# A change to a kernel

A Trainium2 kernel in Tile. Each change is traced through the code before it is run; then its result is given, and at the end why.

## The inputs

From the reference program:

~~~python
D_MODEL = 1024
BATCH = 1
SEQ = 512
DEPTH = 1
N_MEM = 256
HG_HEADS = 4
HG_DK = 128
HG_DV = 128
ML_HEADS = 4
ML_DK = 128
ML_DV = 128
D_HG = HG_HEADS * HG_DV
D_ML = ML_HEADS * ML_DV
D_MIX = D_HG + D_ML
CHUNK = 64
ML_CONV = 4
FFN_CONV = 3
D_FF = 2816
CA_HEADS = 4
CA_DH = D_MODEL // CA_HEADS
ALPHA = (2.0 * DEPTH) ** 0.25
BETA = (8.0 * DEPTH) ** -0.25
LN_EPS = 1e-5
NEG_BIG = -1e30
IN_SIZES = (HG_HEADS * HG_DK, HG_HEADS * HG_DK, D_HG, D_HG,
            ML_HEADS * ML_DK, ML_HEADS * ML_DK, D_ML, D_ML, ML_HEADS, ML_HEADS)
IN_SPLITS = tuple(int(c) for c in np.cumsum(IN_SIZES)[:-1])
D_IN = int(sum(IN_SIZES))
FG_START = int(sum(IN_SIZES[:-1]))
kernel_name = 'hybrid_hgrn2_mlstm_deepnorm'
_first_inputs = setup_inputs
_narrow_inputs = setup_inputs
~~~

The reference program's inputs, by name, type and shape:

~~~text
x: float32 [1, 512, 1024]
mem: float32 [1, 256, 1024]
w_in: float32 [1, 1024, 4104]
b_in: float32 [1, 4104]
hg_lb_logits: float32 [2, 512]
hg_norm_w: float32 [1, 512]
ml_conv_w: float32 [1, 4, 1024]
ml_conv_b: float32 [1, 1024]
ml_norm_w: float32 [1, 512]
w_out: float32 [1, 1024, 1024]
ln1_g: float32 [1, 1024]
ln1_b: float32 [1, 1024]
ca_wq: float32 [1, 1024, 1024]
ca_wkv: float32 [1, 1024, 2048]
ca_wo: float32 [1, 1024, 1024]
ln2_g: float32 [1, 1024]
ln2_b: float32 [1, 1024]
ffn_w_up: float32 [1, 1024, 5632]
ffn_conv_w: float32 [1, 3, 5632]
ffn_conv_b: float32 [1, 5632]
ffn_w_down: float32 [1, 2816, 1024]
ln3_g: float32 [1, 1024]
ln3_b: float32 [1, 1024]
~~~

## The kernel

This version passes the check below.

~~~python
from contextlib import ExitStack
import numpy as np
import concourse.bass as bass
import concourse.tile as tile
from concourse import mybir
from concourse.masks import make_identity
from concourse._compat import with_exitstack
F32 = mybir.dt.float32
F32R = mybir.dt.float32r
I32 = mybir.dt.int32
AF = mybir.ActivationFunctionType
OP = mybir.AluOpType
AX = mybir.AxisListType
PSUM = bass.MemoryType.PSUM
P = 128
S = 512
NB = S // P
D = 1024
KT = D // P
NMEM = 256
DFF = 2816
NPAIR = DFF // P
CH = 64
NCH = S // CH
ALPHA = 2.0 ** 0.25
EPS = 1e-5
QSCALE = P ** -0.5
CSCALE = 256 ** -0.5
WARM = 7
HEAD = ((0, 1), (1, 1), (2, 2), (4, 2), (6, 2))
CONST_PAD, WP_PAD, SM_PAD = 40, 64, 16
HQ, HF, HI, HG, MQ, MK, MV, MO, MI, MF = (0, 512, 1024, 1536, 2048, 2560, 3072, 3584, 4096, 4100)
@with_exitstack
def hybrid_block_kernel(
    ctx: ExitStack,
    tc: tile.TileContext,
    x: bass.AP,
    x_t: bass.AP,
    mem_t: bass.AP,
    cols_in: bass.AP,
    w_in: bass.AP,
    b_in: bass.AP,
    hg_norm_w: bass.AP,
    ml_norm_w: bass.AP,
    w_out: bass.AP,
    ln1_g: bass.AP,
    ln1_b: bass.AP,
    ca_wq: bass.AP,
    ca_wkv: bass.AP,
    ca_wo: bass.AP,
    ln2_g: bass.AP,
    ln2_b: bass.AP,
    ffn_w_up: bass.AP,
    ffn_w_down: bass.AP,
    ln3_g: bass.AP,
    ln3_b: bass.AP,
    out: bass.AP,
):
    nc = tc.nc
    V, A, T, G = nc.vector, nc.scalar, nc.tensor, nc.gpsimd
    const = ctx.enter_context(tc.tile_pool(name="const", bufs=1))
    wp = ctx.enter_context(tc.tile_pool(name="wp", bufs=1))
    xp = ctx.enter_context(tc.tile_pool(name="xp", bufs=1))
    sm = ctx.enter_context(tc.tile_pool(name="sm", bufs=1))
    pm = ctx.enter_context(tc.tile_pool(name="pm", bufs=1, space=PSUM))
    dp = ctx.enter_context(tc.tile_pool(name="dp", bufs=1, space=bass.MemoryType.DRAM))
    def mm_bank():
        return pm.tile([P, 512], F32, name="mm", tag="mm", bufs=5)
    def mx_bank():
        return pm.tile([P, 512], F32, name="mx", tag="mx", bufs=3)
    def X8(dt, name):
        return xp.tile([P, 2048], dt, name=name, tag="X", bufs=10)
    def small(n, name, bufs=4):
        return sm.tile([P, n], F32, name=name, tag=name, bufs=bufs)
    wp.tile([P, WP_PAD], F32, name="wp_pad")
    sm.tile([P, SM_PAD], F32, name="sm_pad")
    def bcast(row, n):
        return bass.AP(tensor=row.tensor, offset=row.offset, ap=[[0, P], [1, n]])
    c3 = lambda t: t.rearrange("p (c t) -> p c t", t=CH)
    b3 = lambda t: t.rearrange("p (b t) -> p b t", t=P)
    def f32(t):
        return t.bitcast(F32)
    w_in0 = w_in[0]
    xraw, raw0 = [], []
    for j, (k0, n) in enumerate(HEAD):
        xr = wp.tile([P, 2048], F32, name="raw", tag="raw", bufs=3)
        xraw.append(xr.rearrange("p (a c) -> p a c", a=4))
        raw0.append(xraw[-1][:, 2:4, :])
        for dst, src in ((raw0[-1], w_in0[:, HI:HI + 512]), (xraw[-1], x_t)):
            nc.sync.dma_start(dst[:, 0:n, :], src[k0 * P:(k0 + n) * P, :].rearrange("(k p) c -> p k c", p=P))
    def load_raw(src_list, shape):
        r = wp.tile([P, 2048], F32, name="raw", tag="raw", bufs=3)
        a, c = shape
        rv = r.rearrange("p (a c) -> p a c", a=a)
        for dst, src in src_list(rv):
            nc.sync.dma_start(dst, src)
        return rv
    def split(src, shape):
        h = wp.tile([P, 1024], F32R, name="wh", tag="wh", bufs=4)
        l = wp.tile([P, 1024], F32R, name="wl", tag="wl", bufs=4)
        a, c = shape
        hv = h.rearrange("p (a c) -> p a c", a=a)
        lv = l.rearrange("p (a c) -> p a c", a=a)
        A.copy(hv, src)
        V.tensor_sub(lv, src, f32(hv))
        return hv, lv
    def slab_units(w, c0, nk):
        k, per = 0, 4
        while k < nk:
            n = min(4, nk - k)
            raw = load_raw(
                lambda rv, k=k, n=n: [(rv[:, j:min(j + per, n), :],
                                       w[(k + j) * P:(k + min(j + per, n)) * P, c0:c0 + 512]
                                       .rearrange("(k p) c -> p k c", p=P)) for j in range(0, n, per)],
                (4, 512))
            for u in range(0, n, 2):
                h, l = split(raw[:, u:u + 2, :], (2, 512))
                yield k + u, 2, h, l
            k += n
    def col_units(w, c0, n):
        for j in range(0, n, 2):
            raw = load_raw(
                lambda rv, j=j: [(rv, w[:, c0 + j * P:c0 + (j + 2) * P]
                                  .rearrange("(k p) c -> p k c", p=P))], (8, 256))
            for i in range(2):
                h, l = split(raw[:, :, i * P:(i + 1) * P], (8, P))
                yield j + i, h, l
    def mm3(ps, ah, al, bh, bl, first, last):
        T.matmul(ps, ah, bh, start=first, stop=False, skip_group_check=True)
        T.matmul(ps, ah, bl, start=False, stop=False, skip_group_check=True)
        T.matmul(ps, al, bh, start=False, stop=last, skip_group_check=True)
    def slab(xh, xl, w, c0, nk, evict, blocks=NB, late=0, mid=None, mid_k=4, halves=False):
        ps = [mm_bank() for _ in range(blocks)]
        held = []
        cuts = [[(ps[b], slice(0, 512))] for b in range(blocks)]
        if halves:
            cuts[-1] = [(ps[-1][:, 0:256], slice(0, 256)), (mm_bank()[:, 0:256], slice(256, 512))]
        def run(b, u, part=None):
            k0, n, h, l = u
            for pb, cs in cuts[b] if part is None else [cuts[b][part]]:
                for i in range(n):
                    k = k0 + i
                    mm3(pb, xh(k, b), xl(k, b), h[:, i, cs], l[:, i, cs], k == 0, k == nk - 1)
        for u in slab_units(w, c0, nk):
            k0, n, h, l = u
            if mid and k0 == mid_k:
                mid()
            if nk - k0 > 2 * late:
                for b in range(blocks):
                    run(b, u)
            else:
                held.append(u)
        if held:
            after = None
            for b in range(blocks):
                for part, (pb, cs) in enumerate(cuts[b]):
                    for u in held:
                        run(b, u, part)
                    if after:
                        after()
                    after = evict(b, pb, cs) if halves else evict(b, pb)
            return after
        else:
            for b in range(blocks):
                evict(b, ps[b])
    def col_tile(ps, h, l, xh, xl):
        for k in range(KT):
            mm3(ps, h[:, k, :], l[:, k, :], xh(k), xl(k), k == 0, k == KT - 1)
    ident = const.tile([P, P], F32, name="ident")
    make_identity(nc, ident)
    warm = const.tile([P, P], F32, name="warm")
    V.memset(warm, 0.0)
    wps = mx_bank()
    for _ in range(WARM):
        T.matmul(wps[:, 0:P], warm, warm, start=True, stop=True)
    neghalf = const.tile([P, 4], F32, name="neghalf")
    G.memset(neghalf, -0.5)
    cols = const.tile([P, 256], F32, name="cols")
    const.tile([P, CONST_PAD], F32, name="const_pad")
    q1 = tc.tile_pool(name="q1", bufs=1)
    q1p = q1.__enter__()
    BIN, MCW, MCB, LBL, FCW, FCB = 0, 32, 64, 72, 80, 80 + 132
    col = lambda i: cols[:, i:i + 1]
    cmask = q1p.tile([P, NB, P], I32, name="cmask")
    G.memset(cmask, 1)
    for b in range(NB):
        G.affine_select(cmask[:, b, :], cmask[:, b, :], pattern=[[1, P]], compare_op=OP.is_ge, fill=0,
                        base=0, channel_multiplier=-1)
    rmask = q1p.tile([P, S], F32, name="rmask")
    V.memset(rmask, 1.0)
    V.memset(rmask.rearrange("p (c t) -> p c t", t=CH)[:, :, 0:1], 0.0)
    attn_sb = [q1p.tile([P, NB, P], F32, name=f"attn{i}") for i in range(2)]
    for t in attn_sb:
        G.memset(t, 0.0)
    def bin_bcast(c0):
        t = q1p.tile([P, 512], F32, name="binb", tag="binb", bufs=2)
        nc.sync.dma_start(t, bcast(b_in[0, c0:c0 + 512], 512))
        return t
    def split_evict(ps, h, l):
        A.copy(h, ps)
        V.tensor_sub(l, ps, f32(h))
    def transpose_block(src, b, hs, ls, mid=None):
        for j in range(2):
            ps = mx_bank()
            for i in range(4):
                k = 4 * j + i
                T.transpose(ps[:, i * P:(i + 1) * P], src[:, k * P:(k + 1) * P], ident)
            split_evict(ps.rearrange("p (k t) -> p k t", k=4),
                        hs[j].rearrange("p (k t) -> p k t", k=4)[:, :, b * P:(b + 1) * P],
                        ls[j].rearrange("p (k t) -> p k t", k=4)[:, :, b * P:(b + 1) * P])
            if mid and j == 0:
                mid()
    def kslice(ts_, k, c0=0, n=S):
        o = (k % 4) * 512 + c0
        return ts_[k // 4][:, o:o + n]
    xTh = [X8(F32R, "xTh") for _ in range(2)]
    xTl = [X8(F32R, "xTl") for _ in range(2)]
    tok = lambda ts_: (lambda k, b: kslice(ts_, k, b * P, P))
    feat = lambda ts_: (lambda k: kslice(ts_, k))
    def tt(name):
        return q1p.tile([P, 512], F32, name=name, tag="T", bufs=20)
    binb = q1p.tile([P, 512], F32, name="binb", tag="binb", bufs=2)
    hv = X8(F32, "hv").rearrange("p (b c) -> p b c", b=NB)
    ps = [mm_bank() for _ in range(NB)]
    with tc.manual_schedule(engines={mybir.EngineType.PE, mybir.EngineType.Activation, mybir.EngineType.DVE}):
        for (k0, n), xr, wr in zip(HEAD, xraw, raw0):
            h = wp.tile([P, 1024], F32R, name="wh", tag="wh", bufs=4).rearrange("p (a c) -> p a c", a=2)
            l = wp.tile([P, 1024], F32R, name="wl", tag="wl", bufs=4).rearrange("p (a c) -> p a c", a=2)
            xk = lambda ts_: ts_[k0 // 4].rearrange("p (a c) -> p a c", a=4)[:, k0 % 4:k0 % 4 + n, :]
            A.copy(h[:, 0:n, :], wr[:, 0:n, :])
            V.tensor_copy(xk(xTh), xr[:, 0:n, :])
            V.tensor_sub(l[:, 0:n, :], wr[:, 0:n, :], f32(h[:, 0:n, :]))
            V.tensor_sub(xk(xTl), xr[:, 0:n, :], f32(xk(xTh)))
            for b in range(NB):
                for i in range(n):
                    k = k0 + i
                    mm3(ps[b], kslice(xTh, k, b * P, P), kslice(xTl, k, b * P, P), h[:, i, :], l[:, i, :],
                        k == 0, k == KT - 1)
    nc.sync.dma_start(binb, bcast(b_in[0, HI:HI + 512], 512))
    for b in range(NB):
        V.tensor_add(hv[:, b, :], ps[b], binb)
    nc.sync.dma_start(cols, cols_in)
    hnw = q1p.tile([P, 512], F32, name="hnw")
    nc.sync.dma_start(hnw, bcast(hg_norm_w, 512))
    mnw = q1p.tile([P, 512], F32, name="mnw")
    nc.sync.dma_start(mnw, bcast(ml_norm_w, 512))
    nbin = const.tile([P, 32], F32, name="nbin")
    V.tensor_scalar(nbin, cols[:, 0:32], -1.0, None, op0=OP.mult)
    l0, l1 = cols[:, LBL:LBL + 4], cols[:, LBL + 4:LBL + 8]
    lbm = small(4, "lbm", 1)
    V.tensor_tensor(lbm, l0, l1, op=OP.max)
    le = small(8, "le", 1)
    V.tensor_sub(le[:, 0:4], l0, lbm)
    V.tensor_sub(le[:, 4:8], l1, lbm)
    A.activation(le, le, AF.Exp)
    ls = small(4, "ls", 1)
    V.tensor_add(ls, le[:, 0:4], le[:, 4:8])
    lr = small(4, "lr", 1)
    V.reciprocal(lr, ls)
    lb = const.tile([P, 4], F32, name="lb")
    oml = const.tile([P, 4], F32, name="oml")
    V.tensor_mul(lb, le[:, 0:4], lr)
    V.tensor_scalar(oml, lb, -1.0, 1.0, op0=OP.mult, op1=OP.add)
    wif = wp.tile([P, KT, 8], F32, name="wif")
    nc.sync.dma_start(wif, w_in0[:, MI:MI + 8].rearrange("(k p) c -> p k c", p=P))
    wifh = wp.tile([P, 1024], F32R, name="wh", tag="wh", bufs=4).rearrange("p (k c) -> p k c", k=KT)
    G.memset(f32(wifh), 0.0)
    for j in range(2):
        src = wif[:, :, 4 * j:4 * j + 4]
        o, o2 = slice(32 * j, 32 * j + 4), slice(64 + 32 * j, 68 + 32 * j)
        A.copy(wifh[:, :, o], src)
        V.tensor_sub(wifh[:, :, o2], src, f32(wifh[:, :, o]))
    bif = q1p.tile([64, 128], F32, name="bif")[:, 0:1]
    nc.sync.dma_start(bif[0:4, :], b_in[0, MI:MI + 4].rearrange("(p o) -> p o", o=1))
    nc.sync.dma_start(bif[32:36, :], b_in[0, MF:MF + 4].rearrange("(p o) -> p o", o=1))
    ps = mm_bank()
    for k in range(KT):
        T.matmul(ps, wifh[:, k, :], kslice(xTh, k), start=(k == 0), stop=False)
        T.matmul(ps, wifh[:, k, :], kslice(xTl, k), start=False, stop=(k == KT - 1))
    row = lambda name: tt(name)[0:4, :]
    z, e = row("z"), row("e")
    V.tensor_scalar(z, ps[32:36, :], bif[32:36, :], None, op0=OP.add)
    V.tensor_tensor(z, z, ps[96:100, :], op=OP.add)
    V.tensor_scalar(e, z, -1.0, None, op0=OP.mult)
    V.tensor_tensor(e, e, z, op=OP.min)
    A.activation(e, e, AF.Exp)
    A.activation(e, e, AF.Ln, bias=1.0)
    V.tensor_scalar(z, z, 0.0, None, op0=OP.min)
    V.tensor_sub(z, z, e)
    bl = row("bl")
    one4 = tt("one4")[0:4, :]
    V.memset(one4, 1.0)
    V.memset(b3(one4)[:, :, 0:1], 0.0)
    V.tensor_tensor_scan(bl, one4, z, 0.0, op0=OP.mult, op1=OP.add)
    ae = tt("ae")
    V.memset(ae, 0.0)
    V.scalar_tensor_tensor(ae[0:4, :], ps[0:4, :], bif[0:4, :], bl, op0=OP.add, op1=OP.subtract)
    V.tensor_tensor(ae[0:4, :], ae[0:4, :], ps[64:68, :], op=OP.add)
    V.memset(one4, 0.0)
    for b in range(1, NB):
        V.tensor_copy(one4[:, b * P:b * P + 1], bl[:, b * P - 1:b * P])
    mrow = z
    V.tensor_tensor_scan(mrow, one4, ae[0:4, :], -1e30, op0=OP.add, op1=OP.max)
    rall = q1p.tile([P, 1280], F32, name="wt", tag="wt", bufs=2)[0:4, :]
    OFF = (0, 512, 896, 1152)
    LEN = (512, 384, 256, 128)
    for j in reversed(range(NB)):
        V.tensor_scalar(rall[:, OFF[j]:OFF[j] + P], mrow[:, j * P:(j + 1) * P], -1.0, None, op0=OP.mult)
        if j < NB - 1:
            V.tensor_scalar(rall[:, OFF[j] + P:OFF[j] + LEN[j]], rall[:, OFF[j + 1]:OFF[j + 1] + LEN[j + 1]],
                            bl[:, (j + 1) * P - 1:(j + 1) * P], None, op0=OP.add)
    V.tensor_add(e, bl, mrow)
    A.activation(ae[32:36, :], e, AF.Exp, scale=-1.0)
    scr = dp.tile([4, 1280], F32, name="scr")
    A.dma_start(scr, rall)
    ps = mx_bank()
    for b in range(NB):
        T.transpose(ps[:, b * 36:(b + 1) * 36], ae[0:36, b * P:(b + 1) * P], ident[0:36, 0:36])
    aec = q1p.tile([P, NB, 36], F32, name="aec")
    V.tensor_copy(aec.rearrange("p b c -> p (b c)"), ps[:, 0:NB * 36])
    lfs, kins = {}, {}
    for i, h, l in col_units(w_in0, HF, 4):
        ps = mm_bank()
        col_tile(ps, h, l, feat(xTh), feat(xTl))
        lf, kin = tt("lf"), tt("kin")
        A.activation(lf, ps, AF.Sigmoid, bias=col(BIN + 4 + i))
        A.activation(kin, ps, AF.Sigmoid, bias=nbin[:, 4 + i:5 + i], scale=-1.0)
        V.tensor_scalar(kin, kin, oml[:, i:i + 1], None, op0=OP.mult)
        lfs[i], kins[i] = lf, kin
    qs = {}
    for i, h, l in col_units(w_in0, HQ, 4):
        ps = mm_bank()
        col_tile(ps, h, l, feat(xTh), feat(xTl))
        q = tt("q")
        A.activation(q, ps, AF.Sigmoid, bias=col(BIN + i))
        V.scalar_tensor_tensor(q, ps, col(BIN + i), q, op0=OP.add, op1=OP.mult)
        qs[i] = q
    hgb = bin_bcast(HG)
    hgate = X8(F32, "hgate").rearrange("p (b c) -> p b c", b=NB)
    def hg_evict(b, ps):
        u = tt("hgu")
        V.tensor_add(u, ps, hgb)
        A.activation(hgate[:, b, :], u, AF.Sigmoid)
        V.tensor_mul(u, u, hnw)
        V.tensor_mul(hgate[:, b, :], hgate[:, b, :], u)
    slab(tok(xTh), tok(xTl), w_in0, HG, KT, hg_evict)
    yTh = [X8(F32R, "yTh") for _ in range(2)]
    yTl = [X8(F32R, "yTl") for _ in range(2)]
    def y_transposes(y, head):
        ps = mx_bank()
        for b in range(NB):
            T.transpose(ps[:, b * P:(b + 1) * P], y[:, b * P:(b + 1) * P], ident)
        split_evict(ps, kslice(yTh, head), kslice(yTl, head))
    def rstd_of(out_, var, n):
        V.tensor_scalar(out_, var, EPS, None, op0=OP.add)
        G.tensor_tensor(out_, out_, neghalf[:, 0:n], op=OP.pow)
    def hgrn_head(hd):
        lf, kin, q = lfs[hd], kins[hd], qs[hd]
        hc = slice(hd * P, (hd + 1) * P)
        A.activation(lf, lf, AF.Ln, bias=lb[:, hd:hd + 1], scale=oml[:, hd:hd + 1])
        bb = tt("bb")
        V.tensor_tensor_scan(bb, rmask, lf, 0.0, op0=OP.mult, op1=OP.add)
        bc = c3(bb)
        ee = X8(F32, "ee")
        d1, e2, e3, e4 = (ee[:, j * 512:(j + 1) * 512] for j in range(4))
        V.tensor_sub(c3(d1), bc, bc[:, :, CH // 2 - 1:CH // 2].to_broadcast([P, NCH, CH]))
        V.tensor_sub(c3(e4), bc[:, :, CH - 1:CH].to_broadcast([P, NCH, CH]), bc)
        A.activation(e2, d1, AF.Exp, scale=-1.0)
        A.activation(d1, d1, AF.Exp)
        A.activation(e4, e4, AF.Exp)
        A.activation(e3, bb, AF.Exp)
        V.tensor_mul(d1, d1, q)
        V.tensor_mul(e2, e2, kin)
        eo = lambda t: t.rearrange("p (b c t) -> p b c t", c=2, t=CH)
        dec = eo(e3)[:, :, :, CH - 1:CH]
        ebl = small(2 * NB, "ebl", 2).rearrange("p (b c) -> p b c", c=2)
        V.tensor_copy(ebl, dec[:, :, :, 0])
        ebb = small(NB, "ebb", 2)
        V.tensor_mul(ebb, ebl[:, :, 0], ebl[:, :, 1])
        dec = lambda c: ebl[:, :, c:c + 1].to_broadcast([P, NB, CH])
        xo = tt("xo")
        kxe, qbo = (xo[:, j * 256:(j + 1) * 256].rearrange("p (b t) -> p b t", t=CH) for j in range(2))
        V.tensor_mul(kxe, eo(e4)[:, :, 0, :], eo(kin)[:, :, 0, :])
        V.tensor_mul(qbo, eo(e3)[:, :, 1, :], eo(q)[:, :, 1, :])
        V.tensor_mul(eo(e4)[:, :, 0, :], kxe, dec(1))
        V.tensor_mul(eo(e4)[:, :, 1, :], eo(e4)[:, :, 1, :], eo(kin)[:, :, 1, :])
        V.tensor_mul(eo(e3)[:, :, 1, :], qbo, dec(0))
        V.tensor_mul(eo(e3)[:, :, 0, :], eo(e3)[:, :, 0, :], eo(q)[:, :, 0, :])
        qe, ke, qb, kx = d1, e2, e3, e4
        at = mx_bank()
        for b in range(NB):
            s = slice(b * P, (b + 1) * P)
            T.matmul(at[:, s], ke[:, s], qe[:, s], start=True, stop=True, skip_group_check=True)
            T.matmul(at[0:CH, b * P + CH:(b + 1) * P], kxe[:, b, :], qbo[:, b, :], start=True, stop=True,
                     skip_group_check=True)
        asb = attn_sb[hd % 2]
        V.copy_predicated(asb.rearrange("p b t -> p (b t)"), cmask.rearrange("p b t -> p (b t)"), at)
        kt = mx_bank()
        for b in range(NB - 1):
            s = slice(b * P, (b + 1) * P)
            T.transpose(kt[:, s], kx[:, s], ident)
        kxT = tt("kxT")
        A.copy(kxT[:, 0:3 * P], kt[:, 0:3 * P])
        up = mx_bank()
        for b in range(NB - 1):
            s = slice(b * P, (b + 1) * P)
            T.matmul(up[:, s], kxT[:, s], hv[:, b, hc], start=True, stop=True)
        st = tt("st")
        V.tensor_copy(st[:, 0:P], up[:, 0:P])
        for b in range(1, NB - 1):
            s = slice(b * P, (b + 1) * P)
            V.scalar_tensor_tensor(st[:, s], st[:, (b - 1) * P:b * P], ebb[:, b:b + 1], up[:, s],
                                   op0=OP.mult, op1=OP.add)
        o = mx_bank()
        for b in range(NB):
            s = slice(b * P, (b + 1) * P)
            T.matmul(o[:, s], asb[:, b, :], hv[:, b, hc], start=True, stop=(b == 0))
            if b:
                T.matmul(o[:, s], qb[:, s], st[:, (b - 1) * P:b * P], start=False, stop=True)
        return o
    def hgrn_out(hd, o):
        hc = slice(hd * P, (hd + 1) * P)
        sq = tt("sq")
        A.activation(sq, o, AF.Square)
        ss = small(4, "ss", 2)
        V.tensor_reduce(ss, b3(sq), axis=AX.X, op=OP.add)
        V.tensor_scalar(ss, ss, 1.0 / P, None, op0=OP.mult)
        rstd_of(ss, ss, 4)
        y = tt("y")
        V.tensor_mul(b3(y), b3(o), hgate[:, :, hc])
        for b in range(NB):
            s = slice(b * P, (b + 1) * P)
            V.tensor_scalar(y[:, s], y[:, s], ss[:, b:b + 1], None, op0=OP.mult)
        y_transposes(y, hd)
    prev = None
    for hd in range(4):
        o = hgrn_head(hd)
        if hd:
            hgrn_out(hd - 1, prev)
        prev = o
    hgrn_out(3, prev)
    mvb = bin_bcast(MV)
    vaug = q1p.tile([P, NB, 4, 129], F32, name="vaug")
    G.memset(vaug[:, :, :, 128:129], 1.0)
    h3 = lambda t: t.rearrange("p (h c) -> p h c", h=4)
    slab(tok(xTh), tok(xTl), w_in0, MV, KT,
         lambda b, ps: V.tensor_add(vaug[:, b, :, 0:P], h3(ps), h3(mvb)))
    kq = {}
    def conv_silu(ps, ft, qscale):
        u, y = tt("u"), tt("cv")
        A.activation(u, ps, AF.Identity, bias=col(BIN + 16 + ft))
        V.tensor_scalar(y, u, col(MCW + 3 * 8 + ft), col(MCB + ft), op0=OP.mult, op1=OP.add)
        for s in (1, 2, 3):
            V.scalar_tensor_tensor(y[:, s:], u[:, :S - s], col(MCW + (3 - s) * 8 + ft), y[:, s:],
                                   op0=OP.mult, op1=OP.add)
        A.activation(u, y, AF.Sigmoid)
        V.scalar_tensor_tensor(u, y, qscale, u, op0=OP.mult, op1=OP.mult)
        return u
    for base, sc in ((MK, 1.0), (MQ, QSCALE)):
        for i, h, l in col_units(w_in0, base, 4):
            ps = mm_bank()
            col_tile(ps, h, l, feat(xTh), feat(xTl))
            kq[base, i] = conv_silu(ps, i + (4 if base == MK else 0), sc)
    memraw = load_raw(lambda rv: [(rv, mem_t.rearrange("(k p) c -> p k c", p=P))], (8, 256))
    mTh, mTl = X8(F32R, "mTh"), X8(F32R, "mTl")
    for j in range(2):
        s = slice(j * 4, (j + 1) * 4)
        m8 = lambda t: t.rearrange("p (a c) -> p a c", a=8)[:, s, :]
        A.copy(m8(mTh), memraw[:, s, :])
        V.tensor_sub(m8(mTl), memraw[:, s, :], f32(m8(mTh)))
    mob = bin_bcast(MO)
    mgate = [tt("mgate") for _ in range(NB)]
    def mo_evict(b, ps):
        V.tensor_add(mgate[b], ps, mob)
        A.activation(mgate[b], mgate[b], AF.Sigmoid)
        V.tensor_mul(mgate[b], mgate[b], mnw)
    yms = {}
    def mlstm_head(hd):
        kT_, qT_ = kq[MK, hd], kq[MQ, hd]
        wt = q1p.tile([P, 1280], F32, name="wt", tag="wt", bufs=2)
        A.dma_start(wt, scr[hd:hd + 1, :].to_broadcast([P, 1280]))
        for j in range(NB):
            w = wt[:, OFF[j]:OFF[j] + LEN[j]]
            A.activation(w, w, AF.Exp, bias=aec[:, j, hd:hd + 1])
            G.affine_select(w[:, 0:P], w[:, 0:P], pattern=[[1, P]], compare_op=OP.is_ge, fill=0.0,
                            base=0, channel_multiplier=-1)
            ps = mx_bank()
            T.matmul(ps[:, 0:LEN[j]], kT_[:, j * P:(j + 1) * P], qT_[:, j * P:], start=True, stop=True)
            V.tensor_mul(w, w, ps[:, 0:LEN[j]])
        y = tt("ym")
        mv = small(8, "mv", 2)
        den = small(4, "den", 2)
        ops = []
        for i in range(NB):
            if i % 2 == 0:
                o = mx_bank()[:, 0:258].rearrange("p (b c) -> p b c", b=2)
                ops.append(o)
            for j in range(i + 1):
                a = OFF[j] + (i - j) * P
                T.matmul(ops[-1][:, i % 2, :], wt[:, a:a + P], vaug[:, j, hd, :],
                         start=(j == 0), stop=(j == i), skip_group_check=True)
            st = small(6, "st6", 2)
            V.bn_stats(st, ops[-1][:, i % 2, 0:P])
            V.bn_aggr(mv[:, 2 * i:2 * i + 2], st)
            V.tensor_scalar(y[:, i * P:(i + 1) * P], ops[-1][:, i % 2, 0:P], mv[:, 2 * i:2 * i + 1], None,
                            op0=OP.subtract)
            if i % 2 == 1:
                dn, dd = den[:, i - 1:i + 1], ops[-1][:, :, P]
                V.scalar_tensor_tensor(dn, dd, -1.0, aec[:, i - 1:i + 1, 32 + hd], op0=OP.mult, op1=OP.max)
                V.tensor_tensor(dn, dn, dd, op=OP.max)
        mvv = mv.rearrange("p (b c) -> p b c", c=2)
        r = small(4, "r", 2)
        V.reciprocal(r, den)
        s_ = small(4, "s_", 4)
        V.tensor_mul(s_, r, r)
        V.tensor_mul(s_, s_, mvv[:, :, 1])
        rstd_of(s_, s_, 4)
        V.tensor_mul(s_, s_, r)
        yms[hd] = y, s_
    def mlstm_out(hd):
        y, s_ = yms[hd]
        for b in range(NB):
            V.scalar_tensor_tensor(b3(y)[:, b, :], b3(y)[:, b, :], s_[:, b:b + 1],
                                   mgate[b][:, hd * P:(hd + 1) * P], op0=OP.mult, op1=OP.mult)
        y_transposes(y, 4 + hd)
    for hd in range(4):
        mlstm_head(hd)
    slab(tok(xTh), tok(xTl), w_in0, MO, KT, mo_evict)
    for hd in range(4):
        mlstm_out(hd)
    mcols = lambda t: (lambda k: t[:, k * 256:(k + 1) * 256])
    mtok = lambda t: (lambda k, b: t[:, k * 256 + b * P:k * 256 + (b + 1) * P])
    wkv = ca_wkv[0]
    kmh, kml = X8(F32R, "kmh"), X8(F32R, "kml")
    for i, h, l in col_units(wkv, 0, KT):
        if i % 2 == 0:
            ps = mm_bank()
        col_tile(ps[:, (i % 2) * 256:(i % 2 + 1) * 256], h, l, mcols(mTh), mcols(mTl))
        if i % 2 == 1:
            s = slice((i - 1) * 256, (i + 1) * 256)
            split_evict(ps, kmh[:, s], kml[:, s])
    q1.__exit__(None, None, None)
    q2 = ctx.enter_context(tc.tile_pool(name="q2", bufs=1))
    xres = [q2.tile([P, D], F32, name=f"xres{b}") for b in range(NB)]
    lng = q2.tile([P, D], F32, name="lng")
    lnb = q2.tile([P, D], F32, name="lnb")
    def H8(dt, name):
        return q2.tile([P, 2048], dt, name=name, tag="H", bufs=5)
    def t2(name, dt=F32):
        return q2.tile([P, 512], dt, name=name, tag="t", bufs=7)
    def ln_load(g, b_):
        nc.sync.dma_start(lng, bcast(g, D))
        nc.sync.dma_start(lnb, bcast(b_, D))
    stats = {}
    def resid(b, ps, c0=0, c1=512):
        if c0 == 0:
            stats[b] = small(24, "st24", 4)
        V.scalar_tensor_tensor(xres[b][:, c0:c1], xres[b][:, c0:c1], ALPHA, ps, op0=OP.mult, op1=OP.add)
        for c in range(c0, c1, 256):
            V.bn_stats(stats[b][:, c // 256 * 6:c // 256 * 6 + 6], xres[b][:, c:c + 256])
    def norm_stats(b):
        mv = small(2, "lnmv", 2)
        V.bn_aggr(mv, stats[b])
        rs = small(1, "lnrs", 2)
        rstd_of(rs, mv[:, 1:2], 1)
        return mv, rs
    def norm_half(b, j, mv, rs):
        s = slice(j * 512, (j + 1) * 512)
        V.scalar_tensor_tensor(xres[b][:, s], xres[b][:, s], mv[:, 0:1], lng[:, s],
                               op0=OP.subtract, op1=OP.mult)
        V.scalar_tensor_tensor(xres[b][:, s], xres[b][:, s], rs, lnb[:, s], op0=OP.mult, op1=OP.add)
    def norm(b):
        mv, rs = norm_stats(b)
        for j in range(2):
            norm_half(b, j, mv, rs)
    def ln1_loads():
        for b in range(NB):
            nc.sync.dma_start(xres[b], x[0, b * P:(b + 1) * P, :])
        ln_load(ln1_g, ln1_b)
    slab(tok(yTh), tok(yTl), w_out[0], 0, KT, lambda b, ps: resid(b, ps), mid=ln1_loads)
    x1h = [H8(F32R, "x1h") for _ in range(2)]
    x1l = [H8(F32R, "x1l") for _ in range(2)]
    def ln1_evict(b, ps):
        resid(b, ps, 512, 1024)
        norm(b)
        return lambda: transpose_block(xres[b], b, x1h, x1l)
    x1_last = slab(tok(yTh), tok(yTl), w_out[0], 512, KT, ln1_evict, late=4)
    vmh, vml = (X8(F32R, n).rearrange("p (b c) -> p b c", b=2) for n in ("vmh", "vml"))
    def v_slab(j, mid=None):
        slab(mtok(mTh), mtok(mTl), wkv, D + j * 512, KT,
             lambda b, ps: split_evict(ps, vmh[:, b, j * 512:(j + 1) * 512], vml[:, b, j * 512:(j + 1) * 512]),
             blocks=2, mid=mid, mid_k=6)
    v_slab(0, x1_last)
    qmh = [X8(F32R, "qmh") for _ in range(2)]
    qml = [X8(F32R, "qml") for _ in range(2)]
    for i, h, l in col_units(ca_wq[0], 0, KT):
        ps = mm_bank()
        col_tile(ps, h, l, feat(x1h), feat(x1l))
        split_evict(ps, kslice(qmh, i), kslice(qml, i))
    oTh = [H8(F32R, "oTh") for _ in range(2)]
    oTl = [H8(F32R, "oTl") for _ in range(2)]
    q4 = lambda t: [t[:, i * 512:(i + 1) * 512] for i in range(4)]
    pT = [list(zip(q4(X8(F32R, "pth")), q4(X8(F32R, "ptl")))),
          list(zip(q4(H8(F32R, "pth2")), [t2("ptl2", F32R) for _ in range(4)]))]
    def attend(b):
        for hp in range(2):
            ps = mm_bank()
            for i in range(2):
                hd = 2 * hp + i
                for k in range(2):
                    f = 2 * hd + k
                    s = slice(f * 256, (f + 1) * 256)
                    mm3(ps[:, i * 256:(i + 1) * 256], kslice(qmh, f, b * P, P), kslice(qml, f, b * P, P),
                        kmh[:, s], kml[:, s], k == 0, k == 1)
            mx = small(2, "smx", 4)
            V.tensor_reduce(mx, ps.rearrange("p (h m) -> p h m", h=2), axis=AX.X, op=OP.max)
            V.tensor_scalar(mx, mx, -CSCALE, None, op0=OP.mult)
            sm_ = small(2, "ssum", 4)
            pr = t2("pr")
            for i in range(2):
                s = slice(i * 256, (i + 1) * 256)
                A.activation(pr[:, s], ps[:, s], AF.Exp, bias=mx[:, i:i + 1], scale=CSCALE,
                             accum_out=sm_[:, i:i + 1])
            V.reciprocal(sm_, sm_)
            for i in range(2):
                s = slice(i * 256, (i + 1) * 256)
                V.tensor_scalar(pr[:, s], pr[:, s], sm_[:, i:i + 1], None, op0=OP.mult)
            ps = mx_bank()
            for j in range(4):
                T.transpose(ps[:, j * P:(j + 1) * P], pr[:, j * P:(j + 1) * P], ident)
            for i in range(2):
                dst = [t.rearrange("p (m t) -> p m t", m=2)[:, :, (b % 2) * P:(b % 2 + 1) * P]
                       for t in pT[b // 2][2 * hp + i]]
                split_evict(ps[:, i * 256:(i + 1) * 256].rearrange("p (m t) -> p m t", m=2), *dst)
    def pv(half):
        for hd in range(4):
            pth, ptl = pT[half][hd]
            ps = mx_bank()
            for i in range(2):
                dt_ = 2 * hd + i
                for m in range(2):
                    s, st = slice(dt_ * P, (dt_ + 1) * P), slice(m * 256, (m + 1) * 256)
                    mm3(ps[:, i * 256:(i + 1) * 256], vmh[:, m, s], vml[:, m, s], pth[:, st], ptl[:, st],
                        m == 0, m == 1)
            j, k = hd // 2, (hd % 2) * 2
            o = lambda t: t[j].rearrange("p (k t) -> p k t", k=4)[:, k:k + 2, half * 256:(half + 1) * 256]
            split_evict(ps.rearrange("p (k t) -> p k t", k=2), o(oTh), o(oTl))
    for b in range(NB):
        attend(b)
    v_slab(1)
    for half in range(2):
        pv(half)
    slab(tok(oTh), tok(oTl), ca_wo[0], 0, KT, lambda b, ps: resid(b, ps),
         mid=lambda: ln_load(ln2_g, ln2_b))
    x2h = [X8(F32R, "x2h") for _ in range(2)]
    x2l = [X8(F32R, "x2l") for _ in range(2)]
    def ln2_evict(b, ps):
        resid(b, ps, 512, 1024)
        norm(b)
        return lambda: transpose_block(xres[b], b, x2h, x2l)
    x2_last = slab(tok(oTh), tok(oTl), ca_wo[0], 512, KT, ln2_evict, late=4)
    hTh = [X8(F32R, "hTh") for _ in range(3)] + [H8(F32R, "hTh2") for _ in range(3)]
    hTl = [X8(F32R, "hTl") for _ in range(3)] + [H8(F32R, "hTl2") for _ in range(2)] + [hTh[5][:, 1024:]]
    def conv3(ps, ft):
        y = t2("fc")
        A.activation(y, ps, AF.Identity, bias=col(FCB + ft), scale=col(FCW + 2 * 44 + ft))
        for s in (1, 2):
            V.scalar_tensor_tensor(y[:, s:], ps[:, :S - s], col(FCW + (2 - s) * 44 + ft), y[:, s:],
                                   op0=OP.mult, op1=OP.add)
        return y
    def ffn_finish(i, pg, pv_):
        g = conv3(pg, i)
        v = conv3(pv_, NPAIR + i)
        A.activation(g, g, AF.Gelu_apprx_tanh)
        V.tensor_mul(g, g, v)
        A.copy(kslice(hTh, i), g)
        V.tensor_sub(kslice(hTl, i), g, f32(kslice(hTh, i)))
    def up_units(i):
        raw = load_raw(lambda rv: [(rv[:, :, j * P:(j + 1) * P],
                                    ffn_w_up[0][:, j * DFF + i * P:j * DFF + (i + 1) * P]
                                    .rearrange("(k p) c -> p k c", p=P)) for j in range(2)], (8, 256))
        return [split(raw[:, :, j * P:(j + 1) * P], (8, P)) for j in range(2)]
    early = 2
    units = [up_units(i) for i in range(early)]
    banks = [[mm_bank(), mm_bank()] for i in range(early)]
    for half in range(2):
        c0 = half * 256
        for i in range(early):
            for j in range(2):
                if (half, i, j) == (0, 1, 1):
                    x2_last()
                h, l = units[i][j]
                col_tile(banks[i][j][:, c0:c0 + 256], h, l, lambda k: kslice(x2h, k, c0, 256),
                         lambda k: kslice(x2l, k, c0, 256))
    for i in range(early):
        ffn_finish(i, *banks[i])
    for i in range(early, NPAIR):
        u = up_units(i)
        b2 = [mm_bank(), mm_bank()]
        for j in range(2):
            col_tile(b2[j], *u[j], feat(x2h), feat(x2l))
        ffn_finish(i, *b2)
    slab(tok(hTh), tok(hTl), ffn_w_down[0], 0, NPAIR, lambda b, ps: resid(b, ps),
         mid=lambda: ln_load(ln3_g, ln3_b))
    def ln3_evict(b, ps, cs):
        resid(b, ps, 512 + cs.start, 512 + cs.stop)
        if cs.stop < 512:
            return
        mv, rs = norm_stats(b)
        for j in range(2):
            norm_half(b, j, mv, rs)
            nc.sync.dma_start(out[0, b * P:(b + 1) * P, j * 512:(j + 1) * 512], xres[b][:, j * 512:(j + 1) * 512])
    slab(tok(hTh), tok(hTl), ffn_w_down[0], 512, NPAIR, ln3_evict, late=4, halves=True)
_INS = ['x', 'x_t', 'mem_t', 'cols_in', 'w_in', 'b_in', 'hg_norm_w', 'ml_norm_w',
        'w_out', 'ln1_g', 'ln1_b', 'ca_wq', 'ca_wkv', 'ca_wo', 'ln2_g', 'ln2_b',
        'ffn_w_up', 'ffn_w_down', 'ln3_g', 'ln3_b']
def build(shapes):
    import concourse.bacc as _bacc
    nc = _bacc.Bacc("TRN2", target_bir_lowering=False, num_devices=1, dynamic_dma_scratch_size=1024)
    args = [nc.dram_tensor(f"in_{n}_dram", shapes[n], F32, kind="ExternalInput").ap() for n in _INS]
    args.append(nc.dram_tensor("out_0_dram", (1, S, D), F32, kind="ExternalOutput").ap())
    with tile.TileContext(nc) as tc:
        hybrid_block_kernel(tc, *args)
    return nc
def laid_out(inputs):
    a = {n: np.asarray(v) for n, v in inputs.items()}
    a["x_t"], a["mem_t"] = a["x"][0].T, a["mem"][0].T
    rows = [a["b_in"][0, 0:4096], a["ml_conv_w"], a["ml_conv_b"], a["hg_lb_logits"],
            a["ffn_conv_w"], a["ffn_conv_b"]]
    a["cols_in"] = np.concatenate([r.reshape(-1, P) for r in rows]).T
    return {n: np.ascontiguousarray(a[n]) for n in _INS}
def kernel(**inputs):
    from concourse.bass_utils import run_bass_kernel_spmd as _run
    arrays = {f"in_{n}_dram": v for n, v in laid_out(inputs).items()}
    nc = build({n: arrays[f"in_{n}_dram"].shape for n in _INS})
    r = _run(nc, [arrays], core_ids=[0])
    return r.results[0]["out_0_dram"]
~~~

## The check

Each version is built for the chip and then run in the instruction-level simulator with its race detector on. The run must end, and the outputs must be finite and agree with the reference within bounds. A version can fail by a data race, a semaphore race, a deadlock, NaN or inf, wrong values, a read of memory that it has not written, or a refusal by the build. The simulator fills memory that was never written with NaN and refuses most reads of bytes that still belong to an earlier tile. Tile gives a tile its slot at its first write; tiles of one tag take their slots in the order in which the code first writes them, while other ready work may be reordered; a deadlock over slots is found when the kernel is built.

## Change 1, to the kernel above

~~~diff
--- before.py
+++ after.py
@@ -27,8 +27,9 @@
 QSCALE = P ** -0.5
 CSCALE = 256 ** -0.5
 WARM = 7
+NQ = NPAIR // 2
 HEAD = ((0, 1), (1, 1), (2, 2), (4, 2), (6, 2))
-CONST_PAD, WP_PAD, SM_PAD = 40, 64, 16
+CONST_PAD, WP_PAD, SM_PAD = 4, 64, 16
 HQ, HF, HI, HG, MQ, MK, MV, MO, MI, MF = (0, 512, 1024, 1536, 2048, 2560, 3072, 3584, 4096, 4100)
 @with_exitstack
 def hybrid_block_kernel(
@@ -95,9 +96,9 @@
         for dst, src in src_list(rv):
             nc.sync.dma_start(dst, src)
         return rv
-    def split(src, shape):
-        h = wp.tile([P, 1024], F32R, name="wh", tag="wh", bufs=4)
-        l = wp.tile([P, 1024], F32R, name="wl", tag="wl", bufs=4)
+    def split(src, shape, skew=0):
+        h = wp.tile([P, 1152], F32R, name="wh", tag="wh", bufs=4)[:, skew:skew + 1024]
+        l = wp.tile([P, 1152], F32R, name="wl", tag="wl", bufs=4)[:, skew:skew + 1024]
         a, c = shape
         hv = h.rearrange("p (a c) -> p a c", a=a)
         lv = l.rearrange("p (a c) -> p a c", a=a)
@@ -129,7 +130,7 @@
         T.matmul(ps, ah, bh, start=first, stop=False, skip_group_check=True)
         T.matmul(ps, ah, bl, start=False, stop=False, skip_group_check=True)
         T.matmul(ps, al, bh, start=False, stop=last, skip_group_check=True)
-    def slab(xh, xl, w, c0, nk, evict, blocks=NB, late=0, mid=None, mid_k=4, halves=False):
+    def slab(xh, xl, w, c0, nk, evict, blocks=NB, late=0, mid=None, mid_k=4, halves=False, pre=None):
         ps = [mm_bank() for _ in range(blocks)]
         held = []
         cuts = [[(ps[b], slice(0, 512))] for b in range(blocks)]
@@ -145,6 +146,8 @@
             k0, n, h, l = u
             if mid and k0 == mid_k:
                 mid()
+            if pre:
+                pre(k0)
             if nk - k0 > 2 * late:
                 for b in range(blocks):
                     run(b, u)
@@ -224,8 +227,8 @@
     ps = [mm_bank() for _ in range(NB)]
     with tc.manual_schedule(engines={mybir.EngineType.PE, mybir.EngineType.Activation, mybir.EngineType.DVE}):
         for (k0, n), xr, wr in zip(HEAD, xraw, raw0):
-            h = wp.tile([P, 1024], F32R, name="wh", tag="wh", bufs=4).rearrange("p (a c) -> p a c", a=2)
-            l = wp.tile([P, 1024], F32R, name="wl", tag="wl", bufs=4).rearrange("p (a c) -> p a c", a=2)
+            h = wp.tile([P, 1152], F32R, name="wh", tag="wh", bufs=4)[:, 0:1024].rearrange("p (a c) -> p a c", a=2)
+            l = wp.tile([P, 1152], F32R, name="wl", tag="wl", bufs=4)[:, 0:1024].rearrange("p (a c) -> p a c", a=2)
             xk = lambda ts_: ts_[k0 // 4].rearrange("p (a c) -> p a c", a=4)[:, k0 % 4:k0 % 4 + n, :]
             A.copy(h[:, 0:n, :], wr[:, 0:n, :])
             V.tensor_copy(xk(xTh), xr[:, 0:n, :])
@@ -246,6 +249,8 @@
     nc.sync.dma_start(mnw, bcast(ml_norm_w, 512))
     nbin = const.tile([P, 32], F32, name="nbin")
     V.tensor_scalar(nbin, cols[:, 0:32], -1.0, None, op0=OP.mult)
+    ncols = const.tile([P, 132], F32, name="ncols")
+    V.tensor_scalar(ncols, cols[:, FCW:FCW + 132], -1.0, None, op0=OP.mult)
     l0, l1 = cols[:, LBL:LBL + 4], cols[:, LBL + 4:LBL + 8]
     lbm = small(4, "lbm", 1)
     V.tensor_tensor(lbm, l0, l1, op=OP.max)
@@ -263,7 +268,7 @@
     V.tensor_scalar(oml, lb, -1.0, 1.0, op0=OP.mult, op1=OP.add)
     wif = wp.tile([P, KT, 8], F32, name="wif")
     nc.sync.dma_start(wif, w_in0[:, MI:MI + 8].rearrange("(k p) c -> p k c", p=P))
-    wifh = wp.tile([P, 1024], F32R, name="wh", tag="wh", bufs=4).rearrange("p (k c) -> p k c", k=KT)
+    wifh = wp.tile([P, 1152], F32R, name="wh", tag="wh", bufs=4)[:, 0:1024].rearrange("p (k c) -> p k c", k=KT)
     G.memset(f32(wifh), 0.0)
     for j in range(2):
         src = wif[:, :, 4 * j:4 * j + 4]
@@ -542,15 +547,16 @@
     q1.__exit__(None, None, None)
     q2 = ctx.enter_context(tc.tile_pool(name="q2", bufs=1))
     xres = [q2.tile([P, D], F32, name=f"xres{b}") for b in range(NB)]
-    lng = q2.tile([P, D], F32, name="lng")
-    lnb = q2.tile([P, D], F32, name="lnb")
+    ln_gb = {}
     def H8(dt, name):
         return q2.tile([P, 2048], dt, name=name, tag="H", bufs=5)
     def t2(name, dt=F32):
-        return q2.tile([P, 512], dt, name=name, tag="t", bufs=7)
+        return q2.tile([P, 512], dt, name=name, tag="t", bufs=9)
     def ln_load(g, b_):
-        nc.sync.dma_start(lng, bcast(g, D))
-        nc.sync.dma_start(lnb, bcast(b_, D))
+        gb = H8(F32, "lngb")
+        ln_gb["g"], ln_gb["b"] = gb[:, 0:D], gb[:, D:2 * D]
+        nc.sync.dma_start(ln_gb["g"], bcast(g, D))
+        nc.sync.dma_start(ln_gb["b"], bcast(b_, D))
     stats = {}
     def resid(b, ps, c0=0, c1=512):
         if c0 == 0:
@@ -566,9 +572,9 @@
         return mv, rs
     def norm_half(b, j, mv, rs):
         s = slice(j * 512, (j + 1) * 512)
-        V.scalar_tensor_tensor(xres[b][:, s], xres[b][:, s], mv[:, 0:1], lng[:, s],
+        V.scalar_tensor_tensor(xres[b][:, s], xres[b][:, s], mv[:, 0:1], ln_gb["g"][:, s],
                                op0=OP.subtract, op1=OP.mult)
-        V.scalar_tensor_tensor(xres[b][:, s], xres[b][:, s], rs, lnb[:, s], op0=OP.mult, op1=OP.add)
+        V.scalar_tensor_tensor(xres[b][:, s], xres[b][:, s], rs, ln_gb["b"][:, s], op0=OP.mult, op1=OP.add)
     def norm(b):
         mv, rs = norm_stats(b)
         for j in range(2):
@@ -652,56 +658,148 @@
         pv(half)
     slab(tok(oTh), tok(oTl), ca_wo[0], 0, KT, lambda b, ps: resid(b, ps),
          mid=lambda: ln_load(ln2_g, ln2_b))
-    x2h = [X8(F32R, "x2h") for _ in range(2)]
-    x2l = [X8(F32R, "x2l") for _ in range(2)]
+    forms = {}
+    for n in ("A11", "A12", "S4", "S3", "S2", "S1", "A22"):
+        t = X8(F32R, "xf").rearrange("p (o k t) -> p o k t", o=2, k=4)
+        forms[n] = t[:, 0], t[:, 1]
+    q4t = lambda t: [t.rearrange("p (o k t) -> p o k t", o=2, k=4)[:, i] for i in range(2)]
+    raws = [X8(F32, "xfr") for _ in range(3)]
+    (fA21, fS3), (fS1, fS2), (fA11, fA12) = (q4t(t) for t in raws)
+    fS4 = fA11
+    def forms_block(b):
+        s = slice((b % 2) * P, (b % 2 + 1) * P)
+        ps = []
+        for j in range(2):
+            pj = mx_bank()
+            for i in range(4):
+                k = 4 * j + i
+                T.transpose(pj[:, i * P:(i + 1) * P], xres[b][:, k * P:(k + 1) * P], ident)
+            ps.append(pj.rearrange("p (k t) -> p k t", k=4))
+        put = lambda n, src: split_evict(src, forms[n][0][:, :, s], forms[n][1][:, :, s])
+        c = lambda t: t[:, :, s]
+        if b < 2:
+            for n, pj, raw in (("A11", ps[0], fA11), ("A12", ps[1], fA12)):
+                put(n, pj)
+                A.copy(c(raw), pj)
+            return
+        A.copy(c(fA21), ps[0])
+        V.tensor_sub(c(fS1), ps[1], c(fA21))
+        V.scalar_tensor_tensor(c(fS2), c(fS1), -1.0, c(fA11), op0=OP.mult, op1=OP.subtract)
+        V.tensor_sub(c(fS3), c(fA11), c(fA21))
+        V.scalar_tensor_tensor(c(fS4), c(fS2), -1.0, c(fA12), op0=OP.mult, op1=OP.subtract)
+        for n, src in (("S4", fS4), ("S3", fS3), ("S2", fS2), ("S1", fS1)):
+            put(n, c(src))
+        put("A22", ps[1])
     def ln2_evict(b, ps):
         resid(b, ps, 512, 1024)
         norm(b)
-        return lambda: transpose_block(xres[b], b, x2h, x2l)
+        return lambda: forms_block(b)
     x2_last = slab(tok(oTh), tok(oTl), ca_wo[0], 512, KT, ln2_evict, late=4)
-    hTh = [X8(F32R, "hTh") for _ in range(3)] + [H8(F32R, "hTh2") for _ in range(3)]
-    hTl = [X8(F32R, "hTl") for _ in range(3)] + [H8(F32R, "hTl2") for _ in range(2)] + [hTh[5][:, 1024:]]
-    def conv3(ps, ft):
-        y = t2("fc")
-        A.activation(y, ps, AF.Identity, bias=col(FCB + ft), scale=col(FCW + 2 * 44 + ft))
-        for s in (1, 2):
-            V.scalar_tensor_tensor(y[:, s:], ps[:, :S - s], col(FCW + (2 - s) * 44 + ft), y[:, s:],
-                                   op0=OP.mult, op1=OP.add)
-        return y
-    def ffn_finish(i, pg, pv_):
-        g = conv3(pg, i)
-        v = conv3(pv_, NPAIR + i)
-        A.activation(g, g, AF.Gelu_apprx_tanh)
-        V.tensor_mul(g, g, v)
-        A.copy(kslice(hTh, i), g)
-        V.tensor_sub(kslice(hTl, i), g, f32(kslice(hTh, i)))
-    def up_units(i):
-        raw = load_raw(lambda rv: [(rv[:, :, j * P:(j + 1) * P],
-                                    ffn_w_up[0][:, j * DFF + i * P:j * DFF + (i + 1) * P]
-                                    .rearrange("(k p) c -> p k c", p=P)) for j in range(2)], (8, 256))
-        return [split(raw[:, :, j * P:(j + 1) * P], (8, P)) for j in range(2)]
-    early = 2
-    units = [up_units(i) for i in range(early)]
-    banks = [[mm_bank(), mm_bank()] for i in range(early)]
-    for half in range(2):
-        c0 = half * 256
-        for i in range(early):
+    hf = [raws[2]] + [H8(F32, "hf") for j in range(5)]
+    def hslice(i):
+        return hf[i // 4][:, (i % 4) * 512:(i % 4 + 1) * 512]
+    blocks = [q2.tile([P, 1024], F32, name="rawx")]
+    for _ in range(3):
+        r = wp.tile([P, 2048], F32, name="raw", tag="raw", bufs=3)
+        blocks += [r[:, 0:1024], r[:, 1024:2048]]
+    def up_forms(q, order):
+        blk = lambda kh, ch: ffn_w_up[q, kh, ch]
+        at = {n: blocks[(4 * q + i) % 7] for i, n in enumerate(order + ("T1",))}
+        r1, r2, r3, r4 = (at[n] for n in ("B11", "B22", "B21", "T1"))
+        load, add = nc.sync.dma_start, lambda d, s_: nc.gpsimd.dma_start(d, s_, accum_op=OP.add)
+        src = {"B11": blk(0, 0), "B22": blk(1, 1), "B21": blk(1, 0)}
+        for n in order:
+            load(at[n], src[n])
+        for n in order:
+            yield split(at[n], (8, P), 16)
+            if n == "B22":
+                add(r2, blk(0, 1))
+        load(r4, blk(0, 0))
+        add(r4, blk(0, 1))
+        add(r1, r2)
+        add(r3, r1)
+        for r in (r2, r1, r4, r3):
+            yield split(r, (8, P), 16)
+    def product(bank, n, u, first, last):
+        (h, l), (fh, fl) = u, forms[n]
+        for j in range(2):
+            for k in range(4):
+                mm3(bank[:, j * 256:(j + 1) * 256], h[:, 4 * j + k, :], l[:, 4 * j + k, :], fh[:, k, :], fl[:, k, :],
+                    first and j == 0 and k == 0, last and j == 1 and k == 3)
+    def quad(q):
+        early = q < 2
+        us = up_forms(q, ("B11", "B21", "B22") if early else ("B22", "B11", "B21"))
+        uu = (hf[3 + q] if early else raws[q % 2]).rearrange("p (c j t) -> p c j t", c=2, j=2)
+        g2 = lambda t: t.rearrange("p (j t) -> p j t", j=2)
+        t1, t2_ = slice(0, 256), slice(256, 512)
+        def kept(bank, name):
+            t = t2(name)
+            A.copy(t, bank)
+            return g2(t)
+        def put(dst, bank, other):
+            V.tensor_tensor(dst, g2(bank), other, op=OP.add)
+        def third():
+            b = mx_bank()
+            product(b, "S4", next(us), True, True)
+            return kept(b, "m3")
+        if not early:
+            m3 = third()
+        bp = mm_bank()
+        product(bp, "A11", next(us), True, False)
+        m1 = kept(bp, "m1")
+        b = mx_bank()
+        product(b, "A12", next(us), True, True)
+        put(uu[:, 0, :, t1], b, m1)
+        if early:
+            yield
+            m3 = third()
+        b4 = mm_bank()
+        product(b4, "S3", next(us), True, False)
+        m7 = kept(b4, "m7")
+        product(bp, "S2", next(us), False, False)
+        u2 = kept(bp, "u2")
+        product(bp, "S1", next(us), False, True)
+        put(uu[:, 1, :, t1], bp, m3)
+        put(uu[:, 1, :, t2_], bp, m7)
+        product(b4, "A22", next(us), False, True)
+        put(uu[:, 0, :, t2_], b4, u2)
+        for c in (1, 0):
+            y = []
             for j in range(2):
-                if (half, i, j) == (0, 1, 1):
-                    x2_last()
-                h, l = units[i][j]
-                col_tile(banks[i][j][:, c0:c0 + 256], h, l, lambda k: kslice(x2h, k, c0, 256),
-                         lambda k: kslice(x2l, k, c0, 256))
-    for i in range(early):
-        ffn_finish(i, *banks[i])
-    for i in range(early, NPAIR):
-        u = up_units(i)
-        b2 = [mm_bank(), mm_bank()]
-        for j in range(2):
-            col_tile(b2[j], *u[j], feat(x2h), feat(x2l))
-        ffn_finish(i, *b2)
+                ft = j * NPAIR + 2 * q + c
+                u, f = uu[:, c, j, :], t2("fc")
+                w = lambda i: ncols[:, i * 44 + ft:i * 44 + ft + 1] if c else col(FCW + i * 44 + ft)
+                A.activation(f, u, AF.Identity, bias=col(FCB + ft), scale=w(2))
+                for d in (1, 2):
+                    V.scalar_tensor_tensor(f[:, d:], u[:, :S - d], w(2 - d), f[:, d:], op0=OP.mult, op1=OP.add)
+                y.append(f)
+            A.activation(y[0], y[0], AF.Gelu_apprx_tanh)
+            V.tensor_mul(hslice(2 * q + c), y[0], y[1])
+    early = [quad(q) for q in range(2)]
+    next(early[0])
+    x2_last()
+    next(early[1])
+    for g in early:
+        for _ in g:
+            pass
+    for q in range(2, NQ):
+        for _ in quad(q):
+            pass
+    hTh, hTl = [], []
+    def h_split(k):
+        j, c = k // 4, k % 4 * 512
+        if c == 0:
+            if j < 5:
+                hTh.append(X8(F32R, "hTh"))
+                hTl.append(X8(F32R, "hTl"))
+            else:
+                hTh.append(H8(F32R, "hTr"))
+                hTl.append(hTh[5][:, 1024:])
+        s = slice(c, c + 1024)
+        A.copy(hTh[j][:, s], hf[j][:, s])
+        V.tensor_sub(hTl[j][:, s], hf[j][:, s], f32(hTh[j][:, s]))
     slab(tok(hTh), tok(hTl), ffn_w_down[0], 0, NPAIR, lambda b, ps: resid(b, ps),
-         mid=lambda: ln_load(ln3_g, ln3_b))
+         mid=lambda: ln_load(ln3_g, ln3_b), pre=h_split)
     def ln3_evict(b, ps, cs):
         resid(b, ps, 512 + cs.start, 512 + cs.stop)
         if cs.stop < 512:
@@ -727,6 +825,8 @@
     a["x_t"], a["mem_t"] = a["x"][0].T, a["mem"][0].T
     rows = [a["b_in"][0, 0:4096], a["ml_conv_w"], a["ml_conv_b"], a["hg_lb_logits"],
             a["ffn_conv_w"], a["ffn_conv_b"]]
+    a["ffn_w_up"] = (a["ffn_w_up"][0].reshape(2, 4, P, 2, NQ, 2, P).transpose(4, 0, 5, 2, 3, 1, 6)
+                     .reshape(NQ, 2, 2, P, 1024))
     a["cols_in"] = np.concatenate([r.reshape(-1, P) for r in rows]).T
     return {n: np.ascontiguousarray(a[n]) for n in _INS}
 def kernel(**inputs):
~~~

### Trace

1. Hunks in order.
 - `CONST_PAD` goes 40 to 4; `NQ = 11`.
 - `split` gets `skew`, and `wh`/`wl` tiles widen to 1152 (also in the head loop and `wifh`).
 - `slab` gets `pre`, called after `mid`.
 - `ncols` [P,132] holds negated conv weights.
 - `lng`/`lnb` become one H tile per `ln_load`; tag `t` goes 7 to 9.
 - `x2h`/`x2l` become seven split `forms` plus three `raws`, all in tag X.
 - The FFN-up becomes a seven-product scheme, with `blocks` (`rawx` plus three `raw` tiles), accumulating DMAs on the gpsimd queue, and banks `bp` and `b4`.
 - `h_split` fills `hTh`/`hTl` during the down slab.
 - The host rearranges `ffn_w_up`.

2. SBUF bytes per partition, with each slot padded to 32.
 - wp: 3×8192 + 8×4608 + 256 + 256 = 61952. X: 81920.
 - q2: xres 16384 + H 40960 + t 18432 + rawx 4096 = 79872, the same as before the change.
 - q1 comes to about 76.9 KB, so q2 decides.
 - const: 512+512+32+1024+32+128+32+32+544 = 2848. sm: about 1536.
 - Total 228128. 224 KiB less the 1024 scratch is 228352. It fits by at most 224 bytes, which is tight. Any hidden constant tiles of the builder are not shown.

3. Does the algebra give the right product? Per token half and feature half, `fS1 = A22-A21`, `fS2 = A21-A22-A11`, `fS3 = A11-A21`, `fS4 = A11+A22-A21-A12`. Weights: r2 = B22+B12, r4 = B11+B12, r1 = B11+B12+B22, r3 = r1+B21.
 - `uu[:,0,:,t1]` = A11B11 + A12B21 = C11.
 - `uu[:,1,:,t1]` = A11B11 + S2r1 + S1r4 + S4B22. S1+S2 = -A11 and S2+S4 = -A12, so it is -C12.
 - `uu[:,1,:,t2_]` replaces S4B22 with S3r2: B12 gets -A11+S3 = -A21, and B22 gets S2+S3 = -A22. It is -C22.
 - `uu[:,0,:,t2_]` = u2 + S3r2 + A22r3: B11 gets A21, B21 gets A22, and B12 and B22 get S2+S3+A22 = 0. It is C21.
 - Feature half 1 is negative, and `w` picks `ncols` when `c` is 1, while the bias stays positive. The signs close.

4. Do the weight forms arrive in order? `up_forms` yields B11, B21, B22 for q<2, matching A11, A12, S4; for q≥2 it yields B22, B11, B21, matching S4, A11, A12. The tail `(r2, r1, r4, r3)` matches S3, S2, S1, A22. `add(r2, blk(0, 1))` runs after the B22 split is traced; `add(r1, r2)` precedes `add(r3, r1)`. The host layout is [q, kh, c, p, (j k col)], and `h[:, 4*j+k,:]` reads it so.

5. Blocks rotate `(4q+i)%7`. Quad 0 uses 0–3 and quad 1 uses 4, 5, 6 and 0. The early interleave loads quad 1's first three blocks (4–6) while quad 0 still holds 0–2; quad 1's T1 in block 0 is issued only after quad 0 has finished. Quad 2 takes 1–4, and quad 10 takes 40..43, that is 5, 6, 0, 1. Accumulating DMAs need the earlier DMA's completion, says the Trainium skill on DMA. Each one names the same tile as its predecessor, and Tile supplies the wait on overlapping accesses. The skill also puts accumulate on GpSimd only, and `nc.gpsimd` issues these.

6. Are operand shapes legal? `A.copy(hv, src)` now gets `hv` [P,8,128] and `src` [P,1024], since `at[n]` is flat. Both have 1024 elements per partition in the same order, and the hardware walks them alike. The Trainium skill states no equal-rank rule. Whether a builder check compares ranks is not printed; this stays a residual risk, not a finding.

7. PSUM. `product` sets start only at j=0,k=0. `first_mm` clears the whole 2 KiB bank's bits over the written quadrants, so j=1's first matmul finds clear bits and overwrites, by the skill page on PSUM. `kept(bp, "m1")` reads mid-group, a synchronised read that the same page allows, and the next `product(bp, "S2", …, False, False)` adds onto set bits. `bp` and `b4` are separate mm tiles: two held `bp` plus one `b4` is three of five. mx needs at most two at once in `forms_block`, of three. `put` has one PSUM input per VectorE instruction.

8. Forms. `fS4 = fA11` aliases. For b=2, columns 0–127 of `fA11` are read by S2 and S3 before the S4 line overwrites them; b=3 does the same on columns 128–255. `A11` and `A12` are complete after b=1. `next(early[0])` uses only those two, and `x2_last()` supplies b=3 before `third()` reads S4. X holds 7+3 = 10 tiles, and the earlier ten X tiles (`qm`, `km`, `vm`, `pth`) have their last readers before these writes.

9. H has five slots. The ln1 tile plus four `x1` make five. `pth2` takes the ln1 slot, and `oT` takes the `x1` slots. The ln2 tile takes the `pth2` slot after `pv(1)`. Then `hf[1..5]` need all five: the `oT` tiles and the ln2 tile end at the second ca_wo slab and `norm(3)`, before `hf[3]` is first written. Early `uu` in `hf[3]`/`hf[4]` is dead before `hslice(12)` and `hslice(16)` are written. `hf[0]` is `raws[2]`, whose last reader as S4 is in `forms_block(3)`.

10. Does the ln3 tile deadlock? At k0=4 `mid()` traces its first write before `pre(4)`, while `hf[1..5]` hold all five H slots. `hf[1]` is released by `h_split(4)` and `h_split(6)`. Those read `hf[1]` and write X tiles, so they need neither an H slot nor the ln3 DMA. Other ready work may pass the waiting write, so the slot comes. `hTr` then takes the slot of `hf[2]`, at k=20.

11. X in the down phase: `hTh`/`hTl` need ten. Forms and `raws[0..1]` give nine after the last quad, and `raws[2]` is released by `h_split(2)`, well before the tenth at k=16. In `hTr`, h uses columns 0–1023 and l uses 1024–2047, pairs 20–21. `pre(k0)` precedes every matmul that reads `kslice(hTh, k)`, and the slab with `late=4` finds them all written.

12. Tag `t`: m3, m7, u2 and two pairs of `fc` fit within nine, each with local readers. The three `raw` tiles of `blocks` are released after quad 10, before the down loads reuse the tag. `skew=16` reads and writes the same columns 16–1039 of 1152.

13. No fault survives. The riskiest new access is the ln3 H tile, closed by `h_split` freeing `hf[1]` through X tiles only. Remaining doubt lies in the SBUF margin and the flat `src` in `split`; either would be a build refusal. The forecast is a pass.

Verdict before the run: it passes the check (chance of passing: 73 in 100).

### Result

The version passed the check. It also gave the right result on a Trainium2 chip.

## Why change 1 passed

A near version deadlocked:

~~~text
DeadlockException: Deadlock detected!
Tile hTh_6485 (needed by I-6487, InstTensorCopy from kernel.py::786) is waiting for a slot of tag 'X' of pool 'xp' (bufs=10); all of that tag's slots are held by hTh_6455, hTh_6461, hTh_6467, hTh_6473, hTh_6479, hTl_6456, hTl_6462, hTl_6468, hTl_6474, hTl_6480.
Tile raw_7087 (needed by I-7088, InstDMACopy from kernel.py::97) is waiting for a slot of tag 'raw' (without tag= or offset=, a tile's tag is its name) of pool 'wp' (bufs=3); all of that tag's slots are held by raw_6907, raw_6977, raw_7047.
[cut]
~~~

From that version to this one (the hunks that bear on the fault; 11 others are left out):

~~~diff
--- before.py
+++ after.py
@@ -131,5 +131,5 @@
         T.matmul(ps, ah, bl, start=False, stop=False, skip_group_check=True)
         T.matmul(ps, al, bh, start=False, stop=last, skip_group_check=True)
-    def slab(xh, xl, w, c0, nk, evict, blocks=NB, late=0, mid=None, mid_k=4, halves=False):
+    def slab(xh, xl, w, c0, nk, evict, blocks=NB, late=0, mid=None, mid_k=4, halves=False, pre=None):
         ps = [mm_bank() for _ in range(blocks)]
         held = []
@@ -147,4 +147,6 @@
             if mid and k0 == mid_k:
                 mid()
+            if pre:
+                pre(k0)
             if nk - k0 > 2 * late:
                 for b in range(blocks):
@@ -779,14 +786,19 @@
         for _ in quad(q):
             pass
-    hT = []
-    for j in range(6):
-        hT.append((X8(F32R, "hTh"), X8(F32R, "hTl")))
-        for i in range(0, 4 if j < 5 else 2, 2):
-            s = slice(i * 512, (i + 2) * 512)
-            A.copy(hT[j][0][:, s], hf[j][:, s])
-            V.tensor_sub(hT[j][1][:, s], hf[j][:, s], f32(hT[j][0][:, s]))
-    hTh, hTl = ([t[i] for t in hT] for i in range(2))
+    hTh, hTl = [], []
+    def h_split(k):
+        j, c = k // 4, k % 4 * 512
+        if c == 0:
+            if j < 5:
+                hTh.append(X8(F32R, "hTh"))
+                hTl.append(X8(F32R, "hTl"))
+            else:
+                hTh.append(H8(F32R, "hTr"))
+                hTl.append(hTh[5][:, 1024:])
+        s = slice(c, c + 1024)
+        A.copy(hTh[j][:, s], hf[j][:, s])
+        V.tensor_sub(hTl[j][:, s], hf[j][:, s], f32(hTh[j][:, s]))
     slab(tok(hTh), tok(hTl), ffn_w_down[0], 0, NPAIR, lambda b, ps: resid(b, ps),
-         mid=lambda: ln_load(ln3_g, ln3_b))
+         mid=lambda: ln_load(ln3_g, ln3_b), pre=h_split)
     def ln3_evict(b, ps, cs):
         resid(b, ps, 512 + cs.start, 512 + cs.stop)
~~~

The risk was the slots holding the split FFN activations. The near version made `hT` of six pairs, `hT.append((X8(F32R, "hTh"), X8(F32R, "hTl")))` for j in 0..5: 12 tiles in tag X, which has `bufs=10`, all written before the down slabs are traced. Its message shows five `hTh` and five `hTl` holding all ten slots while `hTh_6485` waits. Each pair is read by both down slabs, and the first slab needs the sixth pair at k=20 and 21 to finish; until then it holds four of the five `mm` banks, so the second slab, which needs five, cannot make the last reads that would free a slot. The waiting `raw_7087` is likely downstream of that.

The passing version puts five pairs in X, exactly ten tiles. The sixth, two k tiles wide, shares one H tile: `hTh.append(H8(F32R, "hTr"))` with `hTl.append(hTh[5][:, 1024:])`. Through `pre=h_split` the splits run inside the slab, and `hf[1]` to `hf[4]` give H slots back for the ln3 tile and `hTr`, and `hf[0]` gives X its tenth. The deciding rule, a tile waits until its tag has a slot free, comes from the check and the message.

The trace in hindsight. Steps 10 and 11 decided it: ten `hTh`/`hTl` tiles in ten X slots, the sixth pair inside one `hTr` of H, and H slots returned by `h_split(4)`, `h_split(6)` and later calls that need no H slot themselves. Recounted, 228128 of 228352 bytes leaves at most 224, and the block rotation ends at 5, 6, 0, 1. The result settles the two doubts left open: hidden constant tiles and the SBUF margin in step 2, and the flat `src` against `hv` of rank three in step 6, which rested on unseen builder behaviour.

To carry over. When split copies of an activation are read by two later passes, count the tiles of their tag that must be alive together against `bufs`, and check that whatever frees a slot does not need the waiting tile.
